# A change to a kernel

A Trainium2 kernel in Tile. Each change is traced through the code before it is run; then its result is given, and at the end why.

## The inputs

From the reference program:

~~~python
D_MODEL = 1024
BATCH = 1
SEQ = 512
DEPTH = 2
N_MIXERS = 2
N_A = (DEPTH + 1) // 2
N_B = DEPTH // 2
HG_HEAD_DIM = 128
HG_HEADS = D_MODEL // HG_HEAD_DIM
HG_DIM = HG_HEADS * HG_HEAD_DIM
HG_CHUNK = 64
D_INNER = 2 * D_MODEL
SSM_HEAD_DIM = 64
SSM_HEADS = D_INNER // SSM_HEAD_DIM
SSM_GROUPS = 8
SSM_HPG = SSM_HEADS // SSM_GROUPS
SSM_STATE = 128
SSM_CONV = 5
SSD_CHUNK = 128
GN = SSM_GROUPS * SSM_STATE
CONV_DIM = D_INNER + 2 * GN
B_PROJ = 2 * D_INNER + 2 * GN + 2 * SSM_HEADS
D_FF = ((8 * D_MODEL // 3 + 255) // 256) * 256
FFN_CONV = 3
EPS = 1e-6
kernel_name = "hgrn2_mamba2_convglu_bidir_hybrid"
_first_inputs = setup_inputs
_narrow_inputs = setup_inputs
~~~

The reference program's inputs, by name, type and shape:

~~~text
x: float32 [1, 512, 1024]
norm1_w: float32 [2, 1024]
norm2_w: float32 [2, 1024]
a_w_in: float32 [1, 1024, 5120]
a_lb_logits: float32 [3, 1024]
a_norm_w: float32 [1, 128]
a_w_out: float32 [1, 1024, 1024]
b_w_in: float32 [1, 1024, 6208]
b_conv_w: float32 [1, 5, 4096]
b_conv_b: float32 [1, 4096]
b_dt_bias: float32 [1, 2, 32]
b_a_log: float32 [1, 2, 32]
b_d_skip: float32 [1, 32]
b_norm_w: float32 [1, 2048]
b_w_out: float32 [1, 2048, 1024]
ffn_w_in: float32 [2, 1024, 5632]
ffn_conv_w: float32 [2, 3, 2816]
ffn_conv_b: float32 [2, 2816]
ffn_w_out: float32 [2, 2816, 1024]
final_norm_w: float32 [1024]
~~~

## The kernel

This version passes the check below. Parts that the changes do not touch are left out, as marked.

~~~python
# ... lines 1 to 3 stand in the diff
from concourse import mybir
from concourse._compat import with_exitstack
from concourse.masks import make_identity
F32 = mybir.dt.float32
F32R = mybir.dt.float32r
I32 = mybir.dt.int32
U8 = mybir.dt.uint8
AF = mybir.ActivationFunctionType
ALU = mybir.AluOpType
PSUM = bass.MemoryType.PSUM
DRAM = bass.MemoryType.DRAM
P = 128
T = 512
NB = T // P
D = 1024
ND = D // P
EPS = 1e-6
HGH = 8
DI = 2048
NG = 8
# ... lines 24 to 29 stand in the diff
    return bass.AP(tensor=ap.tensor, offset=ap.offset + offset, ap=[ap.ap[0], *dims])
@with_exitstack
def tile_trunk(ctx: ExitStack, tc: tile.TileContext, x, norm1_w, norm2_w, a_w_in, a_lb_logits, a_norm_w, a_w_out,
               b_w_in, b_conv_w, b_conv_b, b_dt_bias, b_a_log, b_d_skip, b_norm_w, b_w_out,
               ffn_w_in, ffn_conv_w, ffn_conv_b, ffn_w_out, final_norm_w, out):
    nc = tc.nc
    V, A, G, PE = nc.vector, nc.scalar, nc.gpsimd, nc.tensor
    cst = ctx.enter_context(tc.tile_pool(name="cst", bufs=1))
    wp = ctx.enter_context(tc.tile_pool(name="wp", bufs=2))
    ps = ctx.enter_context(tc.tile_pool(name="ps", bufs=3, space=PSUM))
    dram = ctx.enter_context(tc.tile_pool(name="dram", bufs=1, space=DRAM))
    def proj_ps():
        return ps.tile([P, T], F32, tag="pp", name="pp", bufs=3)
    def misc_ps():
        return ps.tile([P, T], F32, tag="pm", name="pm", bufs=5)
    ident = cst.tile([P, P], F32, name="ident")
    make_identity(nc, ident)
# ... lines 47 to 50 left out
    h = [cst.tile([P, T], F32, name=f"h{d}") for d in range(ND)]
    uhi = [cst.tile([P, T], F32R, name=f"uhi{d}") for d in range(ND)]
    ulo = [cst.tile([P, T], F32R, name=f"ulo{d}") for d in range(ND)]
    rbc = cst.tile([P, T], F32, name="rbc")
    ssum = cst.tile([P, T], F32, name="ssum")
    rtok = cst.tile([P, NB], F32, name="rtok")
    xp_ctx = ExitStack()
    xpool = xp_ctx.enter_context(tc.tile_pool(name="inp", bufs=1, reuse_waits="tile"))
    xt = xpool.tile([P, 4, NB, 256], F32, name="xt")
    for c in range(4):
        nc.sync.dma_start(xt[:, c], x[0, :, c * 256:(c + 1) * 256].rearrange("(b p) f -> p b f", p=P))
    masks = {}
    colp = cst.tile([P, 4, P], F32, name="colp")
    with tc.tile_pool(name="init", bufs=1, reuse_waits="tile") as ip:
        rows = ip.tile([P, 4, P], F32, name="rows")
        def rowload(g, r, src):
            n = src.shape[0]
            nc.scalar.dma_start(rows[r:r + n, g, :], src)
            return (g, r)
        W_N1 = rowload(0, 0, norm1_w.rearrange("l (d p) -> (l d) p", p=P))
        W_N2 = rowload(0, 16, norm2_w.rearrange("l (d p) -> (l d) p", p=P))
        W_FN = rowload(0, 32, final_norm_w.rearrange("(d p) -> d p", p=P))
# ... lines 73 to 82 left out
        for g, n in enumerate((113, 128, 98, 110)):
            pt = misc_ps()
            PE.transpose(pt[:, :n], rows[:n, g, :], ident[:n, :n])
            V.tensor_copy(colp[:, g, :n], pt[:, :n])
        def col(w, i):
            return colp[:, w[0], w[1] + i:w[1] + i + 1]
# ... lines 89 to 98 left out
        for i, l in enumerate((l0, l1, l2)):
            V.tensor_tensor(lex[:, i, :], l, lmx, ALU.subtract)
        A.activation(fl(lex), fl(lex), AF.Exp)
        V.tensor_tensor(lsm, lex[:, 0, :], lex[:, 1, :], ALU.add)
        V.tensor_tensor(lsm, lsm, lex[:, 2, :], ALU.add)
        V.reciprocal(lsm, lsm)
        V.tensor_tensor(lb, lex[:, 0, :], lsm, ALU.mult)
        V.tensor_scalar(olb, lb, -1.0, 1.0, ALU.mult, ALU.add)
# ... lines 107 to 109 left out
        G.iota(ti, pattern=[[1, P]], base=0, channel_multiplier=0)
        xf = ip.tile([P, P], F32, name="xf")
        ge = ip.tile([P, P], F32, name="ge")
        mU = cst.tile([P, P], U8, name="mU")
        V.tensor_tensor(mU, si, ti, ALU.is_le)
        V.tensor_tensor(si, si, ti, ALU.bitwise_xor)
        V.tensor_copy(xf, si)
        masks[0] = cst.tile([P, P], U8, name="m0")
        V.tensor_scalar(masks[0], xf, 0.0, None, ALU.is_equal)
        for m in (2, 4, 8, 16, 32):
            masks[m] = cst.tile([P, P], U8, name=f"m{m}")
            V.tensor_scalar(ge, xf, float(m), None, ALU.is_ge)
            V.scalar_tensor_tensor(masks[m], xf, float(2 * m), ge, ALU.is_lt, ALU.mult)
    def pv(p):
# ... lines 124 to 158 stand in the diff
    def weave(fill, jobs):
        todo = sorted(((t, i) for i, (_, times) in enumerate(jobs) for t in times), reverse=True)
        t = 0.0
        for c in fill:
            t += c
            while todo and todo[-1][0] <= t:
                next(jobs[todo.pop()[1]][0], None)
        while todo:
            next(jobs[todo.pop()[1]][0], None)
    def even(a, b, n):
        return [a + (b - a) * i / n for i in range(n)]
    def run(g):
# ... lines 171 to 179 stand in the diff
        else:
            sq = tmp.tile([P, T], F32, tag="pr", name="sq", bufs=2)
            A.activation(sq, h[d], AF.Square)
            V.tensor_tensor(ssum, ssum, sq, ALU.add)
    def stats(tmp, bc=True):
# ... lines 185 to 192 stand in the diff
            for b in range(NB):
                V.tensor_scalar(dg[:, b * P:(b + 1) * P], ident, rtok[:, b:b + 1], None, ALU.mult)
# ... lines 195 to 230 stand in the diff
        ylo = [pool.tile([P, T], F32R, name=f"ylo{i}") for i in range(HGH)]
        def t2k(tag, bufs, name=None):
            return pool.tile([P, T], F32, tag=tag, name=name or tag, bufs=bufs)
# ... lines 234 to 244 stand in the diff
                A.activation(s, t, AF.Sigmoid)
# ... lines 246 to 276 stand in the diff
                t = t2k("pr", 2)
                V.tensor_tensor(t, p, rbc, ALU.mult)
                s = t2k("sg_", 1)
                A.activation(s, t, AF.Sigmoid)
                g.append(t2k("g", 3))
                V.tensor_tensor(g[i], t, s, ALU.mult)
        def mix(hd):
            q, F, v, g = heads[hd]
            i = hd % 2
            KF, QB, QF, KB = range(4)
            kq = pool.tile([P, 4, T], F32, tag="kq", name="kq", bufs=2)
            A.activation(kq[:, KF, :], F[:, 0, :], AF.Copy, scale=-1.0, bias=1.0)
            A.activation(kq[:, KB, :], F[:, 1, :], AF.Copy, scale=-1.0, bias=1.0)
            V.tensor_tensor(kq[:, QF, :], q, F[:, 0, :], ALU.mult)
            V.tensor_tensor(kq[:, QB, :], q, F[:, 1, :], ALU.mult)
            at0, at1 = t2k("at0", 2), t2k("at1", 1)
            at2 = pool.tile([P, NB, 256], F32, tag="at2", name="at2", bufs=1)
            diag = pv(at0)
# ... lines 295 to 298 left out
            ks = t2k("km", 2)
            V.tensor_tensor(ks, kq[:, KF, :], kq[:, KB, :], ALU.add)
            p0 = misc_ps()
            for b in range(NB):
                bs = slice(b * P, b * P + P)
                PE.matmul(p0[:, bs], ks[:, bs], q[:, bs], start=True, stop=True)
            yield
            tot = F
            m = 1
            while m < P:
                n2 = T // (2 * m)
                if m < 64:
                    km = t2k("km", 2)
                    A.copy(km.rearrange("p (a b c) -> p a b c", b=2, c=m),
                           view(kq, 0, [[2 * m, n2], [3 * T + m, 2], [1, m]]))
                    pl = misc_ps()
                    for b in range(NB):
                        bs = slice(b * P, b * P + P)
                        qm = view(kq, T + b * P, [[2 * m, P // (2 * m)], [T + m, 2], [1, m]])
                        PE.matmul(pl[:, bs], km[:, bs], qm, start=True, stop=True)
                    if m == 1:
                        A.copy(diag, pv(pl))
                        V.copy_predicated(diag, bmask(masks[0]), pv(p0))
                    else:
                        V.copy_predicated(diag, bmask(masks[m]), pv(pl))
                else:
                    pl = misc_ps()
                    for b in range(NB):
                        PE.matmul(pl[0:64, b * P + 64:b * P + 128], kq[:, KF, b * P:b * P + 64],
                                  kq[:, QF, b * P + 64:b * P + 128], start=True, stop=True)
                        PE.matmul(pl[64:128, b * P:b * P + 64], kq[:, KB, b * P + 64:b * P + 128],
                                  kq[:, QB, b * P:b * P + 64], start=True, stop=True)
                    A.copy(pv(at0[0:64])[:, :, 64:128], pv(pl[0:64])[:, :, 64:128])
                    A.copy(pv(at0[64:128])[:, :, 0:64], pv(pl[64:128])[:, :, 0:64])
                w = T // m
                def tv(half):
                    return view(tot, half, [[w, 2], [2, n2], [0, m]])
                qk2 = view(kq, QF * T + m, [[T, 2], [2 * m, n2], [1, m]])
                kq1 = view(kq, 0, [[T, 2], [2 * m, n2], [1, m]])
# ... lines 338 to 340 left out
                V.tensor_tensor(nt, view(tot, 0, [[w, 2], [2, n2]]), view(tot, 1, [[w, 2], [2, n2]]), ALU.mult)
                tot = nt
                m *= 2
                yield
            pl = misc_ps()
            for s in range(NB):
                t = s ^ 1
                a, c = (KF, QF) if s < t else (KB, QB)
                PE.matmul(pl[:, s * P:(s + 1) * P], kq[:, a, s * P:(s + 1) * P], kq[:, c, t * P:(t + 1) * P],
                          start=True, stop=True)
            A.copy(at1, pl)
            yield
            for off, tb in ((QF * T + 3 * P, 2), (0, 1)):
                e = view(kq, off, [[T, 2], [1, P]])
                V.tensor_tensor(e, e, view(tot, tb, [[NB, 2], [0, P]]), ALU.mult)
            for half in range(2):
                pl = misc_ps()
                a, c = ((KF, QF), (KB, QB))[half]
                o = 256 * (1 - half)
                for b in range(2):
                    s = 2 * half + b
                    PE.matmul(pl[:, b * 256:(b + 1) * 256], kq[:, a, s * P:(s + 1) * P], kq[:, c, o:o + 256],
                              start=True, stop=True)
                A.copy(fl(at2[:, 2 * half:2 * half + 2, :]), pl)
                yield
            po = misc_ps()
            for t in range(NB):
                for s in range(NB):
                    PE.matmul(po[:, t * P:(t + 1) * P], at(s, t), v[:, s, i * P:(i + 1) * P],
                              start=s == 0, stop=s == NB - 1)
            on = t2k("on", 1)
            ss = pool.tile([P, NB], F32, tag="ss", name="ss", bufs=2)
            for t in range(NB):
                A.activation(on[:, t * P:(t + 1) * P], po[:, t * P:(t + 1) * P], AF.Square, accum_out=ss[:, t:t + 1])
            V.tensor_scalar(ss, ss, 1.0 / P, EPS, ALU.mult, ALU.add)
            rs = pool.tile([P, NB], F32, tag="rs", name="rs", bufs=2)
            G.tensor_tensor(rs, ss, nhalf, ALU.pow)
            for t in range(NB):
                A.activation(on[:, t * P:(t + 1) * P], po[:, t * P:(t + 1) * P], AF.Copy, scale=rs[:, t:t + 1])
            yield
            pt = misc_ps()
            for t in range(NB):
                PE.transpose(pt[:, t * P:(t + 1) * P], on[:, t * P:(t + 1) * P], ident)
            y = t2k("y", 1)
            V.scalar_tensor_tensor(y, pt, col(W_AN, 0), g[i], ALU.mult, ALU.mult)
            A.copy(yhi[hd], y)
            V.tensor_tensor(ylo[hd], y, yhi[hd].bitcast(F32), ALU.subtract)
            yield
# ... lines 389 to 447 stand in the diff
            return pool.tile([P, T], F32, tag=tag, name=tag, bufs=bufs)
        col_t = pool.tile([P, NB, NR], F32, name="col_t")
        ec_t = pool.tile([P, NB, NR], F32, name="ec_t")
        dec_t = pool.tile([P, NB, NR], F32, name="dec_t")
        dt_t = pool.tile([P, NB, NR], F32, name="dt_t")
        al_b = pool.tile([P, NR, NB], F32, name="al_b")
        dsk = pool.tile([P, NH], F32, name="dsk")
# ... lines 455 to 514 stand in the diff
            V.memset(t[:, T + 2:T + 4], 0.0)
        def conv(p, i, ch, tag, bufs):
            t = xp[i % 2]
            V.tensor_tensor(t[:, 2:T + 2], p, rbc, ALU.mult)
            c = t2k(tag, bufs)
            A.activation(c, t[:, 0:T], AF.Identity, scale=convcol(0, ch), bias=col(W_CB, ch))
            for k in range(1, 5):
# ... lines 522 to 543 stand in the diff
                z.append(t2k("sz", 2))
                for b in range(2):
                    bs = slice(b * 256, (b + 1) * 256)
                    A.activation(z[c][:, bs], p[:, bs], AF.Silu, scale=rtok[:, 2 * c + b:2 * c + b + 1])
        def h4(ap):
            return ap.rearrange("p n (h e) -> p n h e", e=64)
        def mix(g):
            sb, sc, sx0, sx1, z = groups[g]
            hs = 4 * g
            b_t = pool.tile([P, NB, P], F32, tag="bt", name="bt", bufs=1)
            pt = misc_ps()
            for b in range(NB):
                PE.transpose(pt[:, b * P:(b + 1) * P], sb[:, b * P:(b + 1) * P], ident)
            A.copy(fl(b_t), pt)
            pcb = misc_ps()
            for b in range(NB):
                bs = slice(b * P, (b + 1) * P)
                PE.matmul(pcb[:, bs], sb[:, bs], sc[:, bs], start=True, stop=True)
            cb = t2k("cb", 1)
            A.copy(cb, pcb)
            yield
            x_t = pool.tile([P, NB, 256], F32, tag="xt", name="xt", bufs=1)
            for c in range(2):
                pt = misc_ps()
                for b in range(2):
                    for i, sx in enumerate((sx0, sx1)):
                        o = b * 256 + i * P
                        tb = 2 * c + b
                        PE.transpose(pt[:, o:o + P], sx[:, tb * P:(tb + 1) * P], ident)
                A.copy(fl(x_t[:, 2 * c:2 * c + 2, :]), pt)
            yield
            def hv(t, c0, n, dr):
                return t[:, c0:c0 + n, dr * NH + hs:dr * NH + hs + 4].unsqueeze(3).to_broadcast([P, n, 4, 64])
            xds = []
            for dr in range(2):
                xd = pool.tile([P, 3, 256], F32, tag="xd", name="xd", bufs=2)
                V.tensor_tensor(h4(xd), h4(x_t[:, dr:dr + 3, :]), hv(dec_t, dr, 3, dr), ALU.mult)
                xds.append(xd)
            hin = []
            for dr in range(2):
                yield
# ... lines 585 to 593 stand in the diff
                        prev = order[n - 1]
                        r0 = dr * NH + hs
                        e = al_b[:, r0:r0 + 4, dr + c].unsqueeze(2).to_broadcast([P, 4, 64])
                        V.tensor_tensor(hi[:, c, :].rearrange("p (h e) -> p h e", e=64),
                                        hi[:, prev, :].rearrange("p (h e) -> p h e", e=64), e, ALU.mult)
                        V.tensor_tensor(hi[:, c, :], hi[:, c, :], dst, ALU.add)
                hin.append(hi)
            cd = pool.tile([P, NB], F32, tag="cd", name="cd", bufs=2)
            th = t2k("th", 1)
            for b in range(NB):
                bs = slice(b * P, (b + 1) * P)
                V.scalar_tensor_tensor(th[:, bs], cb[:, bs], 1.0, ident, ALU.mult, ALU.mult, accum_out=cd[:, b:b + 1])
            dx = pool.tile([P, NB, 4], F32, tag="dx", name="dx", bufs=2)
            V.tensor_tensor(dx, dt_t[:, :, NH + hs:NH + hs + 4], cd.unsqueeze(2).to_broadcast([P, NB, 4]), ALU.mult)
            V.tensor_tensor(dx, dx, dsk[:, hs:hs + 4].unsqueeze(1).to_broadcast([P, NB, 4]), ALU.add)
            y = pool.tile([P, NB, 256], F32, tag="y", name="y", bufs=1)
            V.tensor_tensor(h4(y), h4(x_t), dx.unsqueeze(3).to_broadcast([P, NB, 4, 64]), ALU.mult)
            py = [misc_ps(), misc_ps()]
            for j in range(4):
                hd = hs + j
                e2 = []
                for dr in range(2):
                    r = t2k("R", 4)
                    nc.sync.dma_start(r, ac_d[dr * NH + hd:dr * NH + hd + 1, :].to_broadcast([P, T]))
                    e = t2k(f"E{dr}", 2)
                    for b in range(NB):
                        bs = slice(b * P, (b + 1) * P)
                        A.activation(e[:, bs], r[:, bs], AF.Identity, bias=col_t[:, b, dr * NH + hd:dr * NH + hd + 1])
                    e2.append(e)
                V.copy_predicated(pv(e2[1]), bmask(mU), pv(e2[0]))
                w = e2[0]
                A.activation(e2[1], e2[1], AF.Exp)
                V.tensor_tensor(w, e2[1], cb, ALU.mult)
                yield
                for b in range(NB):
                    o = (b % 2) * 256 + j * 64
                    PE.matmul(py[b // 2][:, o:o + 64], w[:, b * P:(b + 1) * P], x_t[:, b, j * 64:(j + 1) * 64],
                              start=True, stop=True)
                dr, c0 = j // 2, 2 * (j % 2)
                cs = [c for c in range(c0, c0 + 2) if (c > 0 if dr == 0 else c < NB - 1)]
                po = misc_ps()
                for i, c in enumerate(cs):
                    PE.matmul(po[:, i * 256:(i + 1) * 256], sc[:, c * P:(c + 1) * P],
                              hin[dr][:, c - 1 if dr == 0 else c, :], start=True, stop=True)
                k = len(cs)
                t = t2k("pr", 2)
                tv = t.rearrange("p (n f) -> p n f", f=256)[:, 0:k, :]
                V.tensor_tensor(h4(tv), h4(po.rearrange("p (n f) -> p n f", f=256)[:, 0:k, :]),
                                hv(ec_t, cs[0], k, dr), ALU.mult)
                V.tensor_tensor(y[:, cs[0]:cs[0] + k, :], y[:, cs[0]:cs[0] + k, :], tv, ALU.add)
            ss = pool.tile([P, NB], F32, tag="ss", name="ss", bufs=2)
            for c in range(2):
                yv = fl(y[:, 2 * c:2 * c + 2, :])
                V.tensor_tensor(yv, yv, py[c], ALU.add)
                V.tensor_tensor(yv, yv, z[c], ALU.mult)
                for b in range(2):
                    bs = slice(b * 256, (b + 1) * 256)
                    A.activation(z[c][:, bs], yv[:, bs], AF.Square, accum_out=ss[:, 2 * c + b:2 * c + b + 1])
            V.tensor_scalar(ss, ss, 1.0 / 256, EPS, ALU.mult, ALU.add)
            rs = pool.tile([P, NB], F32, tag="rs", name="rs", bufs=2)
            G.tensor_tensor(rs, ss, nhalf, ALU.pow)
            for b in range(NB):
                A.activation(y[:, b, :], y[:, b, :], AF.Copy, scale=rs[:, b:b + 1])
            yield
            yield
            yield
            yield
            yhi, ylo = [], []
            for i in range(2):
                yhi.append(pool.tile([P, T], F32R, tag="yh", name="yh", bufs=6))
                ylo.append(pool.tile([P, T], F32R, tag="yl", name="yl", bufs=6))
                pt = misc_ps()
                for b in range(NB):
                    PE.transpose(pt[:, b * P:(b + 1) * P], y[:, b, i * P:(i + 1) * P], ident)
                n = col(W_BN, 2 * g + i)
                A.activation(yhi[i], pt, AF.Copy, scale=n)
                V.scalar_tensor_tensor(ylo[i], pt, n, yhi[i].bitcast(F32), ALU.mult, ALU.subtract)
            ys[g] = (yhi, ylo)
# ... lines 672 to 678 stand in the diff
                yield from proj_group(g)
                if 2 <= g < 6:
                    if g % 2 == 0:
                        part = out_part(g - 2, g, None)
                    for c in part:
                        yield c
                        left[g] -= c
                        if left[g] <= 0:
                            break
# ... lines 688 to 718 stand in the diff
_OUTS = [((1, 512, 1024), 'float32')]
def kernel(**inputs):
    import numpy as _np
    import concourse.bacc as _bacc
    import concourse.tile as _tile
    from concourse import mybir as _mybir
    from concourse.bass_utils import run_bass_kernel_spmd as _run
    nc = _bacc.Bacc("TRN2", target_bir_lowering=False, num_devices=1)
    arrays, args = {}, []
    for name in _INS:
        a = _np.ascontiguousarray(inputs[name])
        arrays[f"in_{name}_dram"] = a
        args.append(nc.dram_tensor(f"in_{name}_dram", a.shape, _mybir.dt.from_np(a.dtype), kind="ExternalInput").ap())
    for i, (shape, dtype) in enumerate(_OUTS):
        dt = _mybir.dt.from_np(_np.dtype(dtype))
        args.append(nc.dram_tensor(f"out_{i}_dram", shape, dt, kind="ExternalOutput").ap())
# ... lines 735 to 737 left out
    got = tuple(r.results[0][f"out_{i}_dram"] for i in range(len(_OUTS)))
    return got[0]
~~~

## The check

Each version is built for the chip and then run in the instruction-level simulator with its race detector on. The run must end, and the outputs must be finite and agree with the reference within bounds. A version can fail by a data race, a semaphore race, a deadlock, NaN or inf, wrong values, a read of memory that it has not written, or a refusal by the build. The simulator fills memory that was never written with NaN and refuses most reads of bytes that still belong to an earlier tile. Tile gives a tile its slot at its first write; tiles of one tag take their slots in the order in which the code first writes them, while other ready work may be reordered; a deadlock over slots is found when the kernel is built.

## Change 1, to the kernel above

~~~diff
--- before.py
+++ after.py
@@ -1,3 +1,4 @@
+from collections import deque
 from contextlib import ExitStack
 import concourse.bass as bass
 import concourse.tile as tile
@@ -24,6 +25,8 @@
 NH = 32
 DFF = 2816
 NFF = DFF // P
+FHALF = (12, 10)
+ARTANH = (0.11619523831039165, 0.1085165786592581, 0.14296291676788242, 0.19999850679099573, 0.33333333668798704)
 def fl(t):
     return t.rearrange("p a b -> p (a b)")
 def view(ap, offset, dims):
@@ -124,35 +127,58 @@
         return p.rearrange("p (a b) -> p a b", b=P)
     def bmask(m):
         return m.unsqueeze(1).to_broadcast([P, NB, P])
-    def slab(parts, nk):
-        whi = wp.tile([P, 8, 256], F32R, tag="whi", name="whi")
-        wlo = wp.tile([P, 8, 256], F32R, tag="wlo", name="wlo")
+    plan, ready = deque(), deque()
+    def want(key, parts, nk):
         for k0 in range(0, nk, 4):
-            k1 = min(nk, k0 + 4)
-            raw = wp.tile([P, 4, 256], F32, tag="raw", name="raw", bufs=3)
-            c0 = 0
-            for src in parts:
-                n = src.shape[1]
-                nc.sync.dma_start(raw[:, :k1 - k0, c0:c0 + n], src[k0 * P:k1 * P].rearrange("(k p) c -> p k c", p=P))
-                c0 += n
-            r = raw[:, :k1 - k0, :c0]
-            A.copy(whi[:, k0:k1, :c0], r)
-            V.tensor_tensor(wlo[:, k0:k1, :c0], r, whi[:, k0:k1, :c0].bitcast(F32), ALU.subtract)
-        return whi, wlo
+            plan.append((key, [x[k0 * P:min(nk, k0 + 4) * P] for x in parts]))
+    def want_out(key, w_out, k0, nk):
+        for c in range(4):
+            want((key, c), [w_out[k0 * P:(k0 + nk) * P, c * 256:(c + 1) * 256]], nk)
+    def piece(parts):
+        nk = parts[0].shape[0] // P
+        raw = wp.tile([P, 4, 256], F32, tag="raw", name="raw", bufs=3)
+        c0 = 0
+        for src in parts:
+            n = src.shape[1]
+            nc.sync.dma_start(raw[:, :nk, c0:c0 + n], src.rearrange("(k p) c -> p k c", p=P))
+            c0 += n
+        hi = wp.tile([P, 4, 256], F32R, tag="whi", name="whi", bufs=4)
+        lo = wp.tile([P, 4, 256], F32R, tag="wlo", name="wlo", bufs=4)
+        r = raw[:, :nk, :c0]
+        A.copy(hi[:, :nk, :c0], r)
+        V.tensor_tensor(lo[:, :nk, :c0], r, hi[:, :nk, :c0].bitcast(F32), ALU.subtract)
+        return hi, lo
+    def take(key, ahead=2):
+        got = []
+        while (ready or plan) and (ready[0][0] if ready else plan[0][0]) == key:
+            if not ready:
+                k, parts = plan.popleft()
+                ready.append((k, piece(parts)))
+            got.append(ready.popleft()[1])
+        assert got, key
+        while plan and len(ready) < ahead:
+            k, parts = plan.popleft()
+            ready.append((k, piece(parts)))
+        def part(i, k, c0, n=P):
+            return got[k // 4][i][:, k % 4, c0:c0 + n]
+        return part
     def mm3(dst, lhi, llo, rhi, rlo, start, stop):
         PE.matmul(dst, lhi, rhi, start=start, stop=False)
         PE.matmul(dst, lhi, rlo, start=False, stop=False)
         PE.matmul(dst, llo, rhi, start=False, stop=stop)
     def proj_ch(p, w, c0):
+        yield from proj_chs([(p, w, c0)])
+    def proj_chs(ps):
         for k in range(ND):
-            mm3(p, w[0][:, k, c0:c0 + P], w[1][:, k, c0:c0 + P], uhi[k], ulo[k], k == 0, k == ND - 1)
+            for p, w, c0 in ps:
+                mm3(p, w(0, k, c0), w(1, k, c0), uhi[k], ulo[k], k == 0, k == ND - 1)
             if k % 2:
-                yield 2
+                yield 2 * len(ps)
     def proj_tok(p, w, blks):
         for i, b in enumerate(blks):
             bs = slice(b * P, b * P + P)
             for k in range(ND):
-                mm3(p[:, i * 256:(i + 1) * 256], uhi[k][:, bs], ulo[k][:, bs], w[0][:, k, :], w[1][:, k, :],
+                mm3(p[:, i * 256:(i + 1) * 256], uhi[k][:, bs], ulo[k][:, bs], w(0, k, 0, 256), w(1, k, 0, 256),
                     k == 0, k == ND - 1)
                 if k % 4 == 3:
                     yield 2
@@ -171,9 +197,11 @@
         for _ in g:
             pass
     def prep(d, w, tmp):
+        split(d, w)
+        squares(d, tmp)
+    def split(d, w):
         A.activation(uhi[d], h[d], AF.Copy, scale=col(w, d))
         V.scalar_tensor_tensor(ulo[d], h[d], col(w, d), uhi[d].bitcast(F32), ALU.mult, ALU.subtract)
-        squares(d, tmp)
     def squares(d, tmp):
         if d == 0:
             A.activation(ssum, h[d], AF.Square)
@@ -185,8 +213,10 @@
         pst = misc_ps()
         for b in range(NB):
             PE.matmul(pst[:, b:b + 1], ssum[:, b * P:(b + 1) * P], ones[:, 0:1], start=True, stop=True)
+        scales(tmp, pst[:, 0:NB], bc)
+    def scales(tmp, sums, bc=True):
         ms = tmp.tile([P, NB], F32, tag="ms", name="ms", bufs=2)
-        V.tensor_scalar(ms, pst[:, 0:NB], 1.0 / D, EPS, ALU.mult, ALU.add)
+        V.tensor_scalar(ms, sums, 1.0 / D, EPS, ALU.mult, ALU.add)
         G.tensor_tensor(rtok, ms, nhalf, ALU.pow)
         if bc:
             dg = tmp.tile([P, T], F32, tag="pr", name="dg", bufs=2)
@@ -195,36 +225,66 @@
             pb = misc_ps()
             PE.matmul(pb, ones, dg, start=True, stop=True)
             A.copy(rbc, pb)
-    def out_proj(w_out, k0, yhi, ylo, after):
+    def out_proj(key, yhi, ylo, after):
         nk = len(yhi)
         for c in range(4):
-            ws = []
-            for s in range(0, nk, 8):
-                n = min(8, nk - s)
-                r = (k0 + s) * P
-                ws.append((slab([w_out[r:r + n * P, c * 256:(c + 1) * 256]], n), s, n))
+            w = take((key, c))
             for i in range(2):
                 d = 2 * c + i
                 p = proj_ps()
-                for (whi, wlo), s, n in ws:
-                    for k in range(n):
-                        mm3(p, whi[:, k, i * P:(i + 1) * P], wlo[:, k, i * P:(i + 1) * P], yhi[s + k], ylo[s + k],
-                            s + k == 0, s + k == nk - 1)
-                        if k % 2:
-                            yield 2
+                for k in range(nk):
+                    mm3(p, w(0, k, i * P), w(1, k, i * P), yhi[k], ylo[k], k == 0, k == nk - 1)
+                    if k % 2:
+                        yield 2
                 V.tensor_tensor(h[d], h[d], p, ALU.add)
                 if after is not None:
                     after(d)
+    w_in = a_w_in[0]
+    for j in range(HGH // 2):
+        for i in range(5):
+            want(("a", j, i), [w_in[:, 1024 * i + 256 * j:1024 * i + 256 * (j + 1)]], ND)
+    want_out("ao0", a_w_out[0], 0, 6)
+    want_out("ao1", a_w_out[0], 6, 2)
+    def want_ffn(l):
+        w_in, f = ffn_w_in[l], 0
+        for n in FHALF:
+            for f0 in range(f, f + n, 2):
+                want((l, "g", f0), [w_in[:, f0 * P:f0 * P + 256]], ND)
+                want((l, "v", f0), [w_in[:, DFF + f0 * P:DFF + f0 * P + 256]], ND)
+            want_out((l, f), ffn_w_out[l], f, n)
+            f += n
+    want_ffn(0)
+    w_in = b_w_in[0]
+    for g in range(NG):
+        want(("bc", g), [w_in[:, 4096 + P * g:4096 + P * (g + 1)], w_in[:, 5120 + P * g:5120 + P * (g + 1)]], ND)
+        if g == 0:
+            want("dt", [w_in[:, 6208 - P:6208]], ND)
+        want(("x", g), [w_in[:, 2048 + 256 * g:2048 + 256 * (g + 1)]], ND)
+        want(("z", g), [w_in[:, 256 * g:256 * (g + 1)]], ND)
+        if 2 <= g < 6:
+            for c in ((0, 1), (2, 3))[g % 2]:
+                k = g - 2 - g % 2
+                want((("bo", k), c), [b_w_out[0][2 * k * P:(2 * k + 4) * P, c * 256:(c + 1) * 256]], 4)
+    want_out(("bo", 4), b_w_out[0], 8, 4)
+    want_out(("bo", 6), b_w_out[0], 12, 2)
+    want_out(("bo", 7), b_w_out[0], 14, 2)
+    want_ffn(1)
     for d in range(ND):
         px = misc_ps()
         for b in range(NB):
             PE.transpose(px[:, b * P:(b + 1) * P], xt[:, d // 2, b, (d % 2) * P:(d % 2 + 1) * P], ident)
         V.tensor_copy(h[d], px)
-        prep(d, W_N1, xpool)
-    stats(xpool)
+        split(d, W_N1)
+    sq = xpool.tile([P, 256], F32, name="sq")
+    sqs = xpool.tile([P, 4, NB], F32, name="sqs")
+    for c in range(4):
+        for b in range(NB):
+            A.activation(sq, xt[:, c, b, :], AF.Square, accum_out=sqs[:, c, b:b + 1])
+    for c in range(1, 4):
+        V.tensor_tensor(sqs[:, 0, :], sqs[:, 0, :], sqs[:, c, :], ALU.add)
+    scales(xpool, sqs[:, 0, :])
     xp_ctx.close()
     def hgrn2():
-        w_in = a_w_in[0]
         st = ExitStack()
         pool = st.enter_context(tc.tile_pool(name="hg", bufs=1, reuse_waits="tile"))
         yhi = [pool.tile([P, T], F32R, name=f"yhi{i}") for i in range(HGH)]
@@ -234,11 +294,16 @@
         heads = {}
         def proj_pair(j):
             q, F = [], []
-            wq = slab([w_in[:, 256 * j:256 * (j + 1)]], 8)
-            wf = slab([w_in[:, 1024 + 256 * j:1024 + 256 * (j + 1)]], 8)
+            pq, pf = [proj_ps(), proj_ps()], [None, None]
+            wq = take(("a", j, 0))
+            if j == 0:
+                wf = take(("a", j, 1))
+                pf = [misc_ps(), misc_ps()]
+                yield from proj_chs([(pp, w, i * P) for pair, w in ((pq, wq), (pf, wf)) for i, pp in enumerate(pair)])
             for i in range(2):
-                p = proj_ps()
-                yield from proj_ch(p, wq, i * P)
+                p = pq[i]
+                if j > 0:
+                    yield from proj_ch(p, wq, i * P)
                 t = t2k("pr", 2)
                 V.tensor_tensor(t, p, rbc, ALU.mult)
                 s = t2k("sg_", 1)
@@ -246,31 +311,34 @@
                 q.append(t2k("q", 3))
                 V.tensor_tensor(q[i], t, s, ALU.mult)
                 F.append(pool.tile([P, 2, T], F32, tag="F", name="F", bufs=2))
-            def gate(i, dr, w):
-                p = proj_ps()
-                yield from proj_ch(p, w, i * P)
+            def gate(i, dr, w, p=None):
+                if p is None:
+                    p = proj_ps()
+                    yield from proj_ch(p, w, i * P)
                 t = t2k("pr", 2)
                 V.tensor_tensor(t, p, rbc, ALU.mult)
                 A.activation(t, t, AF.Sigmoid)
                 hd = 2 * j + i
                 V.tensor_scalar(F[i][:, dr, :], t, olb[:, hd:hd + 1], lb[:, hd:hd + 1], ALU.mult, ALU.add)
+            if j > 0:
+                wf = take(("a", j, 1))
             for i in range(2):
-                yield from gate(i, 0, wf)
-            wb = slab([w_in[:, 2048 + 256 * j:2048 + 256 * (j + 1)]], 8)
+                yield from gate(i, 0, wf, pf[i])
+            wb = take(("a", j, 2))
             for i in range(2):
                 yield from gate(i, 1, wb)
             g = []
             v = pool.tile([P, NB, 256], F32, tag="v", name="v", bufs=2)
             for i in range(2):
                 heads[2 * j + i] = (q[i], F[i], v, g)
-            wv = slab([w_in[:, 3072 + 256 * j:3072 + 256 * (j + 1)]], 8)
+            wv = take(("a", j, 3))
             for c in range(2):
                 p = proj_ps()
                 yield from proj_tok(p, wv, (2 * c, 2 * c + 1))
                 for b in range(2):
                     A.activation(v[:, 2 * c + b, :], p[:, b * 256:(b + 1) * 256], AF.Copy,
                                  scale=rtok[:, 2 * c + b:2 * c + b + 1])
-            wg = slab([w_in[:, 4096 + 256 * j:4096 + 256 * (j + 1)]], 8)
+            wg = take(("a", j, 4))
             for i in range(2):
                 p = proj_ps()
                 yield from proj_ch(p, wg, i * P)
@@ -389,59 +457,67 @@
         def fill():
             for j in range(HGH // 2):
                 yield from proj_pair(j)
-            yield from out_proj(a_w_out[0], 0, yhi[:6], ylo[:6], None)
+            yield from out_proj("ao0", yhi[:6], ylo[:6], None)
         jobs = [(mix(i), even(*w, 13)) for i, w in enumerate((
             (50, 128), (90, 168), (130, 208), (170, 248), (210, 284), (250, 316), (290, 336), (318, 352)))]
         with tc.manual_schedule(engines={mybir.EngineType.PE}):
             weave(fill(), jobs)
-        run(out_proj(a_w_out[0], 6, yhi[6:], ylo[6:], lambda d: prep(d, (W_N2[0], W_N2[1]), pool)))
+        run(out_proj("ao1", yhi[6:], ylo[6:], lambda d: prep(d, (W_N2[0], W_N2[1]), pool)))
         stats(pool)
         st.close()
     def ffn(l, after, fin):
         st = ExitStack()
         pool = st.enter_context(tc.tile_pool(name="ffn", bufs=1, reuse_waits="tile"))
-        w_in, w_out = ffn_w_in[l], ffn_w_out[l]
         gp = [pool.tile([P, T + 2], F32, name=f"gp{i}") for i in range(2)]
         for g in gp:
             V.memset(g[:, 0:1], 0.0)
             V.memset(g[:, T + 1:T + 2], 0.0)
-        def unit(f, wg, wv, i):
-            p = proj_ps()
-            run(proj_ch(p, wg, i * P))
+        def gate(f, p):
             g = gp[f % 2]
             V.tensor_tensor(g[:, 1:T + 1], p, rbc, ALU.mult)
             c = pool.tile([P, T], F32, tag="c", name="c", bufs=2)
             A.activation(c, g[:, 0:T], AF.Identity, scale=col(W_FW[l], f), bias=col(W_FB, l * NFF + f))
             for k in (1, 2):
                 V.scalar_tensor_tensor(c, g[:, k:k + T], col(W_FW[l], k * NFF + f), c, ALU.mult, ALU.add)
-            s = pool.tile([P, T], F32, tag="s", name="s", bufs=2)
+            s = pool.tile([P, T], F32, tag="s", name="s", bufs=3)
             A.activation(s, c, AF.Silu)
             V.tensor_tensor(s, s, rbc, ALU.mult)
-            p = proj_ps()
-            run(proj_ch(p, wv, i * P))
+            return s
+        def val(s, p):
             V.tensor_tensor(s, s, p, ALU.mult)
             yh = pool.tile([P, T], F32R, tag="yh", name="yh", bufs=13)
             yl = pool.tile([P, T], F32R, tag="yl", name="yl", bufs=13)
             A.copy(yh, s)
             V.tensor_tensor(yl, s, yh.bitcast(F32), ALU.subtract)
             return yh, yl
+        def proj(w, i):
+            p = proj_ps()
+            run(proj_ch(p, w, i * P))
+            return p
         f = 0
-        for n, aft in ((12, None), (10, lambda d: after(d, pool))):
+        for n, aft in zip(FHALF, (None, lambda d: after(d, pool))):
             ys = []
             f0 = f
             while f < f0 + n:
-                wg = slab([w_in[:, f * P:f * P + 256]], 8)
-                wv = slab([w_in[:, DFF + f * P:DFF + f * P + 256]], 8)
+                wg = take((l, "g", f))
+                if f == 0:
+                    wv = take((l, "v", f))
+                    pg, pv = [proj_ps(), proj_ps()], [misc_ps(), misc_ps()]
+                    run(proj_chs([(p, w, i * P) for pair, w in ((pg, wg), (pv, wv)) for i, p in enumerate(pair)]))
+                    gs = [gate(f + i, pg[i]) for i in range(2)]
+                else:
+                    gs = [gate(f + i, proj(wg, i)) for i in range(2)]
+                    wv = take((l, "v", f))
+                    pv = [None, None]
                 for i in range(2):
-                    ys.append(unit(f + i, wg, wv, i))
+                    ys.append(val(gs[i], proj(wv, i) if pv[i] is None else pv[i]))
                 f += 2
-            run(out_proj(w_out, f0, [y[0] for y in ys], [y[1] for y in ys], aft))
+            run(out_proj((l, f0), [y[0] for y in ys], [y[1] for y in ys], aft))
         fin(pool)
         st.close()
     def mamba():
         st = ExitStack()
         pool = st.enter_context(tc.tile_pool(name="mb", bufs=1, reuse_waits="tile"))
-        w_in = b_w_in[0]
         H0, H1 = 64, 128
         NR = 2 * NH
         def t2k(tag, bufs):
@@ -455,60 +531,6 @@
         ac_d = dram.tile([NR, T], F32, name="ac_d")
         al_d = dram.tile([NR, NB], F32, name="al_d")
         nc.gpsimd.dma_start(dsk, b_d_skip.to_broadcast([P, NH]))
-        wd = slab([w_in[:, 6208 - P:6208]], 8)
-        p = proj_ps()
-        run(proj_ch(p, wd, 0))
-        def r64(tag, bufs=2):
-            return t2k(tag, bufs)[H0:H1]
-        bias = pool.tile([P, 1], F32, name="dtb")[H0:H1]
-        alog = pool.tile([P, 1], F32, name="alog")[H0:H1]
-        nc.gpsimd.dma_start(bias, b_dt_bias[0].rearrange("a (b c) -> (a b) c", c=1))
-        nc.gpsimd.dma_start(alog, b_a_log[0].rearrange("a (b c) -> (a b) c", c=1))
-        na = pool.tile([P, 1], F32, name="na")[H0:H1]
-        A.activation(na, alog, AF.Exp)
-        V.tensor_scalar(na, na, -1.0, None, ALU.mult)
-        x1, e, s, s2, acc = r64("sx"), r64("sz"), r64("th", 1), r64("pr"), r64("cb", 1)
-        V.tensor_tensor(x1, p[H0:H1], rbc[H0:H1], ALU.mult)
-        V.tensor_scalar(x1, x1, bias, None, ALU.add)
-        A.activation(e, x1, AF.Abs)
-        A.activation(e, e, AF.Exp, scale=-1.0)
-        V.tensor_scalar(s, e, 2.0, None, ALU.add)
-        V.reciprocal(s, s)
-        V.tensor_tensor(s, s, e, ALU.mult)
-        V.tensor_tensor(s2, s, s, ALU.mult)
-        V.tensor_scalar(acc, s2, 1.0 / 19, None, ALU.mult)
-        for k in (17, 15, 13, 11, 9, 7, 5, 3):
-            V.scalar_tensor_tensor(acc, acc, 1.0 / k, s2, ALU.add, ALU.mult)
-        V.scalar_tensor_tensor(s, acc, 1.0, s, ALU.add, ALU.mult)
-        V.tensor_scalar(x1, x1, 0.0, None, ALU.max)
-        dt = r64("sc")
-        V.scalar_tensor_tensor(dt, s, 2.0, x1, ALU.mult, ALU.add)
-        la, cu, on = r64("E0"), r64("E1"), r64("R", 4)
-        V.tensor_scalar(la, dt, na, None, ALU.mult)
-        V.memset(on, 1.0)
-        V.tensor_scalar(e, dt, 1e-38, None, ALU.max)
-        A.activation(e, e, AF.Ln)
-        for b in range(NB):
-            bs = slice(b * P, (b + 1) * P)
-            V.tensor_tensor_scan(cu[0:NH, bs], on[0:NH, bs], la[0:NH, bs], 0.0, ALU.mult, ALU.add)
-            rev = [[-1, P]]
-            V.tensor_tensor_scan(view(cu[NH:NR], b * P + P - 1, rev), on[NH:NR, bs],
-                                 view(la[NH:NR], b * P + P - 1, rev), 0.0, ALU.mult, ALU.add)
-        al = pool.tile([P, NB], F32, name="al")[H0:H1]
-        V.tensor_copy(al[0:NH], view(cu[0:NH], P - 1, [[P, NB]]))
-        V.tensor_copy(al[NH:NR], view(cu[NH:NR], 0, [[P, NB]]))
-        nc.sync.dma_start(ac_d, cu)
-        nc.sync.dma_start(al_d, al)
-        nc.sync.dma_start(al_b, al_d.rearrange("(o a) b -> o a b", o=1).to_broadcast([P, NR, NB]))
-        V.tensor_tensor(e, e, cu, ALU.subtract)
-        for src, dst, fn in ((cu, ec_t, AF.Exp), (e, col_t, AF.Copy), (dt, dt_t, AF.Copy)):
-            pt = misc_ps()
-            for b in range(NB):
-                PE.transpose(pt[:, b * NR:(b + 1) * NR], src[:, b * P:(b + 1) * P], ident[H0:H1, H0:H1])
-            A.activation(fl(dst), pt[:, 0:NB * NR], fn)
-        V.tensor_tensor(dec_t, col_t, al_b.rearrange("p r b -> p b r"), ALU.add)
-        A.activation(fl(dec_t), fl(dec_t), AF.Exp)
-        A.activation(fl(al_b), fl(al_b), AF.Exp)
         xp = [pool.tile([P, T + 4], F32, name=f"xp{i}") for i in range(2)]
         for t in xp:
             V.memset(t[:, 0:2], 0.0)
@@ -522,22 +544,87 @@
                 V.scalar_tensor_tensor(c, t[:, k:k + T], convcol(k, ch), c, ALU.mult, ALU.add)
             A.activation(c, c, AF.Silu)
             return c
+        def r64(tag, bufs=2):
+            return t2k(tag, bufs)[H0:H1]
+        def steps(x1):
+            bias = pool.tile([P, 1], F32, name="dtb")[H0:H1]
+            alog = pool.tile([P, 1], F32, name="alog")[H0:H1]
+            nc.gpsimd.dma_start(bias, b_dt_bias[0].rearrange("a (b c) -> (a b) c", c=1))
+            nc.gpsimd.dma_start(alog, b_a_log[0].rearrange("a (b c) -> (a b) c", c=1))
+            na = pool.tile([P, 1], F32, name="na")[H0:H1]
+            A.activation(na, alog, AF.Exp)
+            V.tensor_scalar(na, na, -1.0, None, ALU.mult)
+            e, s, s2, acc = r64("sz"), r64("th", 1), r64("pr"), r64("E1")
+            V.tensor_scalar(x1, x1, bias, None, ALU.add)
+            A.activation(e, x1, AF.Abs)
+            A.activation(e, e, AF.Exp, scale=-1.0)
+            V.tensor_scalar(s, e, 2.0, None, ALU.add)
+            V.reciprocal(s, s)
+            V.tensor_tensor(s, s, e, ALU.mult)
+            V.tensor_tensor(s2, s, s, ALU.mult)
+            V.tensor_scalar(acc, s2, ARTANH[0], None, ALU.mult)
+            for k in ARTANH[1:]:
+                V.scalar_tensor_tensor(acc, acc, k, s2, ALU.add, ALU.mult)
+            V.scalar_tensor_tensor(s, acc, 1.0, s, ALU.add, ALU.mult)
+            V.tensor_scalar(x1, x1, 0.0, None, ALU.max)
+            dt = r64("E0")
+            V.scalar_tensor_tensor(dt, s, 2.0, x1, ALU.mult, ALU.add)
+            la, cu, on = r64("R", 4), r64("R", 4), r64("R", 4)
+            V.tensor_scalar(la, dt, na, None, ALU.mult)
+            V.memset(on, 1.0)
+            V.tensor_scalar(e, dt, 1e-38, None, ALU.max)
+            A.activation(e, e, AF.Ln)
+            for b in range(NB):
+                bs = slice(b * P, (b + 1) * P)
+                V.tensor_tensor_scan(cu[0:NH, bs], on[0:NH, bs], la[0:NH, bs], 0.0, ALU.mult, ALU.add)
+                rev = [[-1, P]]
+                V.tensor_tensor_scan(view(cu[NH:NR], b * P + P - 1, rev), on[NH:NR, bs],
+                                     view(la[NH:NR], b * P + P - 1, rev), 0.0, ALU.mult, ALU.add)
+            al = pool.tile([P, NB], F32, name="al")[H0:H1]
+            V.tensor_copy(al[0:NH], view(cu[0:NH], P - 1, [[P, NB]]))
+            V.tensor_copy(al[NH:NR], view(cu[NH:NR], 0, [[P, NB]]))
+            nc.sync.dma_start(ac_d, cu)
+            nc.sync.dma_start(al_d, al)
+            nc.sync.dma_start(al_b, al_d.rearrange("(o a) b -> o a b", o=1).to_broadcast([P, NR, NB]))
+            V.tensor_tensor(e, e, cu, ALU.subtract)
+            yield
+            for src, dst, fn in ((cu, ec_t, AF.Exp), (e, col_t, AF.Copy), (dt, dt_t, AF.Copy)):
+                pt = misc_ps()
+                for b in range(NB):
+                    PE.transpose(pt[:, b * NR:(b + 1) * NR], src[:, b * P:(b + 1) * P], ident[H0:H1, H0:H1])
+                A.activation(fl(dst), pt[:, 0:NB * NR], fn)
+            V.tensor_tensor(dec_t, col_t, al_b.rearrange("p r b -> p b r"), ALU.add)
+            A.activation(fl(dec_t), fl(dec_t), AF.Exp)
+            A.activation(fl(al_b), fl(al_b), AF.Exp)
         groups = {}
         def proj_group(g):
-            wbc = slab([w_in[:, 4096 + P * g:4096 + P * (g + 1)], w_in[:, 5120 + P * g:5120 + P * (g + 1)]], 8)
+            wbc = take(("bc", g))
             r = []
+            pd = None
             for i, (tag, bufs, ch) in enumerate((("sb", 1, 16 + g), ("sc", 2, 24 + g))):
                 p = proj_ps()
-                yield from proj_ch(p, wbc, i * P)
+                if g == 0 and i == 0:
+                    pd = proj_ps()
+                    wd = take("dt")
+                    yield from proj_chs([(p, wbc, 0), (pd, wd, 0)])
+                else:
+                    yield from proj_ch(p, wbc, i * P)
                 r.append(conv(p, i, ch, tag, bufs))
-            wx = slab([w_in[:, 2048 + 256 * g:2048 + 256 * (g + 1)]], 8)
+                if pd is not None and i == 0:
+                    x1 = r64("cb", 1)
+                    V.tensor_tensor(x1, pd[H0:H1], rbc[H0:H1], ALU.mult)
+            wx = take(("x", g))
             for i in range(2):
                 p = proj_ps()
                 yield from proj_ch(p, wx, i * P)
                 r.append(conv(p, i, 2 * g + i, "sx", 2))
+                if g == 0 and i == 0:
+                    step0 = steps(x1)
+                    next(step0)
+                    groups["steps"] = step0
             z = []
             groups[g] = (*r, z)
-            wz = slab([w_in[:, 256 * g:256 * (g + 1)]], 8)
+            wz = take(("z", g))
             for c in range(2):
                 p = proj_ps()
                 yield from proj_tok(p, wz, (2 * c, 2 * c + 1))
@@ -585,9 +672,11 @@
                 hi = pool.tile([P, 3, 256], F32, tag=f"hin{dr}", name="hin", bufs=1)
                 pa, pb = misc_ps(), misc_ps()
                 order = (0, 1, 2) if dr == 0 else (2, 1, 0)
+                dsts = (pa[:, 0:256], pa[:, 256:512], pb[:, 0:256])
+                for dst, c in zip(dsts, order):
+                    PE.matmul(dst, b_t[:, dr + c, :], xds[dr][:, c, :], start=True, stop=True)
                 for n, c in enumerate(order):
-                    dst = (pa[:, 0:256], pa[:, 256:512], pb[:, 0:256])[n]
-                    PE.matmul(dst, b_t[:, dr + c, :], xds[dr][:, c, :], start=True, stop=True)
+                    dst = dsts[n]
                     if n == 0:
                         A.copy(hi[:, c, :], dst)
                     else:
@@ -672,7 +761,7 @@
             yield
         ys = {}
         def out_part(g0, g1, after):
-            return out_proj(b_w_out[0], 2 * g0, [y for g in range(g0, g1) for y in ys[g][0]],
+            return out_proj(("bo", g0), [y for g in range(g0, g1) for y in ys[g][0]],
                             [y for g in range(g0, g1) for y in ys[g][1]], after)
         def fill():
             for g in range(NG):
@@ -688,31 +777,47 @@
             yield from out_part(4, 6, None)
             yield from out_part(6, 7, None)
         left = {2: 16, 3: 99, 4: 16, 5: 99}
-        jobs, t = [], 0
+        def step_columns():
+            run(groups["steps"])
+            yield
+        jobs, t = [(step_columns(), [56])], 8
         for g in range(NG):
-            jobs.append((mix(g), [t + o for o in (35, 42, 44, 48, 51, 56, 61, 66, 71, 74, 77, 80, 88)]))
+            late = 16 if g == 0 else 0
+            jobs.append((mix(g), [t + late + o for o in (35, 42, 44, 48, 51, 56, 61, 66, 71, 74, 77, 80, 88)]))
             t += 64 if 2 <= g < 6 else 48
         with tc.manual_schedule(engines={mybir.EngineType.PE}):
             weave(fill(), jobs)
         run(out_part(7, 8, lambda d: prep(d, (W_N2[0], W_N2[1] + 8), pool)))
         stats(pool)
         st.close()
+    ot = []
+    def out_tile(d, pool):
+        squares(d, pool)
+        A.activation(h[d], h[d], AF.Copy, scale=col(W_FN, d))
+        if d == 0:
+            ot.extend(misc_ps() for _ in range(NB))
+        if d < 4:
+            for b in range(NB):
+                PE.transpose(ot[b][:, d * P:(d + 1) * P], h[d][:, b * P:(b + 1) * P], ident)
     def final(pool):
         stats(pool, bc=False)
-        for d in range(ND):
-            V.tensor_scalar(h[d], h[d], col(W_FN, d), None, ALU.mult)
+        ot.extend(proj_ps() for _ in range(3))
+        ot.append(misc_ps())
         for b in range(NB):
-            o = pool.tile([P, D], F32, tag="o", name="o", bufs=2)
-            for c in range(2):
-                pt = misc_ps()
-                for i in range(4):
-                    PE.transpose(pt[:, i * P:(i + 1) * P], h[4 * c + i][:, b * P:(b + 1) * P], ident)
-                A.activation(o[:, c * T:(c + 1) * T], pt, AF.Copy, scale=rtok[:, b:b + 1])
-            nc.sync.dma_start(out[0, b * P:(b + 1) * P, :], o)
+            for d in range(4, ND):
+                PE.transpose(ot[4 + b][:, (d - 4) * P:(d - 3) * P], h[d][:, b * P:(b + 1) * P], ident)
+        for i, p in enumerate(ot):
+            o = pool.tile([P, T], F32, tag="o", name="o", bufs=8)
+            b = i % NB
+            if i % 2:
+                A.activation(o, p, AF.Copy, scale=rtok[:, b:b + 1])
+            else:
+                V.tensor_scalar(o, p, rtok[:, b:b + 1], None, ALU.mult)
+            nc.sync.dma_start(out[0, b * P:(b + 1) * P, i // NB * T:(i // NB + 1) * T], o)
     hgrn2()
     ffn(0, lambda d, pool: prep(d, (W_N1[0], W_N1[1] + 8), pool), stats)
     mamba()
-    ffn(1, squares, final)
+    ffn(1, out_tile, final)
 _INS = ['x', 'norm1_w', 'norm2_w', 'a_w_in', 'a_lb_logits', 'a_norm_w', 'a_w_out', 'b_w_in', 'b_conv_w', 'b_conv_b',
         'b_dt_bias', 'b_a_log', 'b_d_skip', 'b_norm_w', 'b_w_out', 'ffn_w_in', 'ffn_conv_w', 'ffn_conv_b',
         'ffn_w_out', 'final_norm_w']
~~~

### Trace

1. Diff in order.
 - Imports: `deque`, `FHALF`, five `ARTANH` coefficients.
 - `slab` becomes `want`/`piece`/`take`. Tags `whi`/`wlo` go from 2 tiles [P,8,256] to 4 tiles [P,4,256]; `raw` stays at 3.
 - `proj_chs` interleaves several outputs. `prep` is split into `split` and `squares`, `stats` gains `scales`, `out_proj` takes a key.
 - The plan is filled, and the first norm sums `xt` directly.
 - HGRN: pair 0 runs q and f together, with `pf` in tag `pm`.
 - FFN: gates run before values, `s` bufs=3, first unit fused.
 - Mamba: `steps` moves into group 0, tags `cb`, `sz`, `E0`, `E1`, `R`; the `hin` matmuls are grouped; job times shift.
 - Final: `ot` holds eight PSUM banks, `o` has 8 tiles of [P,T].

2. Does the plan order match the takes? HGRN wants ("a",j,0..4) and takes 0,1,2,3,4, for j=0 too. ao0 covers rows 0-5, ao1 rows 6-7. FFN half one: g,v for f=0,2..10, then ((l,0),c); half two starts at 12 and covers 10. Mamba: bc0, dt, x0, z0; at g=2 k=0 with c=0,1; at g=3 k=0 with c=2,3; g=4,5 use k=2. `out_part(g-2,g)` uses key ("bo",g-2), and nk=4 costs 8 per c, so `left[2]=16` breaks on the last yield of c=1, before `take` of c=2. The tail keys 4, 6, 7 have rows 8, 12, 14, equal to 2*g0. Every `assert got` holds.

3. Piece indexing: `got[k // 4][i][:, k % 4, c0:c0 + n]`. For nk=6 the pieces hold 4 and 2 slices, for 10 they hold 4,4,2; k=9 gives piece 2, slice 1, which was written. For dt only columns 0-127 are written, and `w(0,k,0)` reads 128. No unwritten byte is read.

4. Can prefetch deadlock over `whi`? HGRN j=0: `take` of q gives pieces 0,1 and prefetches 2,3; `take` of f then issues pieces 4,5 before any q matmul appears in the code. Piece 4 needs piece 0's slot. The q/f matmuls need only pieces 0-3, `uhi`, `ulo` and four PSUM banks, all produced earlier. Only the copies to pieces 4,5 are held; the matmuls are ready work on another engine, and they release piece 0. First writes stay in code order. The same test for nk=12: three pieces taken plus two ahead is five on four slots; the fifth waits for piece 0, whose matmuls need only pieces 0-2. DVE adds that free `pp` are independent of the held piece and may go ahead. No cycle.

5. PSUM slots: 3 `pp` and 5 `pm` make 8 banks. HGRN j=0: two `pp`, two `pm`, before the first mix at 50. For j>0 `pq` is named early, but each tile gets its slot at its own first matmul. Interleaved groups in `proj_chs` sit in separate tiles, hence separate banks, so `start` of one clears no bits of another, as the Trainium skill's PSUM page describes for a zero region.

6. First norm: `sqs[:, c, b]` accumulates 256 features of token block b; three adds make 1024. `scales` multiplies by 1/D, fills `rtok` and, through `dg`, `rbc`. The tokens sit on partitions as `rtok` wants. All twelve summed extra columns and the four first ones are written before being read.

7. Step sizes in Mamba: s = e/(2+e), at most 1/3. Horner gives s2*(0.3333+s2*(0.2+s2*(0.14296+s2*(0.1085+0.1162*s2)))), then (acc+1)*s, doubled, plus max(x,0). That is 2·artanh with adjusted upper terms, near the series 1/3,1/5,1/7,1/9. At s2=1/9 the tail differences are tiny. Operands all start at partition 64; the scan halves keep their former starts.

8. Tag `sz`, bufs=2: `e`, z0, z1 of group 0. z1 needs e's slot, and e's last readers are the transposes in the second part of `steps`. Fill time for group 0: 16+8+8+8+8+8=56. The job at 56 fires on the last yield of `proj_tok` for c=1, before the z1 activation in code. So e is released by earlier PE work. `steps` was primed after sx0, at 32. Tag `cb`: x1's last read is in the first part; mix(0) writes `cb` at 59. `R` holds la, cu, on, with four slots. `dec_t`, `ec_t` and `col_t` are written at 56, before mix(0) reads them.

9. Shifted schedule: mix(0) at 59,66,68,72,75,80,85,90,95,98,101,104,112; mix(1) at 91,98,100,104,107,112... `cb` of mix(0) is last read at 90, mix(1) writes it at 91. `xt`: last read 95, rewritten 98. `hin`: read 95, rewritten from 104. `y` has bufs=1: mix(0) transposes it at 112, while mix(1) first writes y at 107. Does this close a loop? The held DVE write of y(1) waits for those transposes. PE work of mix(1) before them is only the `hin` matmuls; `py` of mix(1) is first written in its segment at 112, and the tie pops index 1, mix(0), first. The transposes need y(0), already scaled, and a `pm` slot freed by operations independent of y(1). So PE reaches them, and the inversion resolves. Later mixes end at t+88 against t+99 or later.

10. Are `ys` ready? ys[1] is set at 56+88=144, and `out_part(0,2)` starts at 152. ys[3] at 256 against 280; ys[5] at 384 against 456; ys[6] at 448 against 456. Dictionary reads succeed.

11. `hin` matmuls: pa columns 0-255 and 256-511 are each one complete group, then ACT and DVE read. The second `start` clears bits, not data. Tile orders same-bank engine accesses, so no bank conflict.

12. FFN: local `pv` hides the function `pv`, but `ffn` calls no such function. Two gates keep two `s` tiles, bufs=3; `gp[f % 2]` differs between them. Space rises by 2 KiB for `s` and 8 KiB for `o`. The printed FFN tiles come to roughly 86 KiB, `wp` 44, constants near 57: about 187 of 208 KiB, more than 5 away.

13. Final: `squares(d)` reads unscaled h before ACT scales it in place; the scaled tile is then transposed. ot[0..3] take four `pm`; `pst` takes the fifth and is released before ot[7]; ot[4..6] take three `pp` after the output projections. All eight are written over 512 columns: d=0..3 in the callback, d=4..7 in `final`. Output row block i%4, column half i//4 match. PSUM reads are on ACT and DVE only.

14. Lines for constants and `convcol` are left out; nothing above rests on changing them. The riskiest new access is the first write of y in mix(1) at 107, ahead of its predecessor's transposes at 112. It is closed by the tie order and by `py` being first written only after them; the prefetch of step 4 closes likewise. No fault was found, so a pass is forecast.

Verdict before the run: it passes the check (chance of passing: 83 in 100).

### Result

The version passed the check.

## Why change 1 passed

A near version deadlocked:

~~~text
DeadlockException: Deadlock detected!
Tile pm_12997 (needed by I-12998, InstMatmult from kernel.py::215) is waiting for a slot of tag 'pm' (without tag= or offset=, a tile's tag is its name) of pool 'ps' (bufs=5); all of that tag's slots are held by pm_12663, pm_12664, pm_12665, pm_12666, pm_12977.
If the tiles on a line above must be live at the same time, raise bufs= for their tag or give some of them another tag.
  line 840, in kernel: with _tile.TileContext(nc) as tc:
~~~

From that version to this one:

~~~diff
--- before.py
+++ after.py
@@ -801,10 +801,10 @@
                 PE.transpose(ot[b][:, d * P:(d + 1) * P], h[d][:, b * P:(b + 1) * P], ident)
     def final(pool):
+        stats(pool, bc=False)
+        ot.extend(proj_ps() for _ in range(3))
         ot.append(misc_ps())
-        ot.extend(proj_ps() for _ in range(3))
-        for d in range(4, ND):
-            for b in range(NB):
+        for b in range(NB):
+            for d in range(4, ND):
                 PE.transpose(ot[4 + b][:, (d - 4) * P:(d - 3) * P], h[d][:, b * P:(b + 1) * P], ident)
-        stats(pool, bc=False)
         for i, p in enumerate(ot):
             o = pool.tile([P, T], F32, tag="o", name="o", bufs=8)
~~~

The easiest place to break is the end of the second FFN. Tag `pm` has 5 slots. The `d == 0` call of `out_tile` adds four `misc_ps()` tiles to `ot`. Each is first written by a transpose there, and each keeps its slot until its copy into `o`. That copy needs `rtok`, which `stats(pool, bc=False)` produces through `pst`, itself a `pm` tile.

In the passing version `stats(pool, bc=False)` stands first in `final`. `pst` takes the fifth slot, and `V.tensor_scalar(ms, sums, ...)` reads it and frees it. `ot.append(misc_ps())` then takes that slot when it is first written. `ot[4]` to `ot[6]` use the three `pp` slots.

The near version transposed into the fifth `ot` tile of tag `pm` before calling `stats`. Its message lists pm_12663 to pm_12666, four consecutive tiles, and pm_12977 as holders. The waiting pm_12997 is needed by an `InstMatmult` at `kernel.py::215`. By the diff's line numbers that is `PE.matmul(pst[:, b:b + 1], ...)` in `stats`, so pm_12997 is `pst`. `pst` waited for an `ot` copy, and every copy waited for `rtok` from `pst`. The deciding rule comes from the code and the message: a tag's slots go out in first-write order, and a tile whose result frees the others must not come after they fill the tag. Tile finds this cycle while building, so that version gives no program.

On a chip. No chip run of this version is shown, and a pass in the simulator leaves that open.

The trace in hindsight. The forecast was right. Step 13 decided it: "`pst` takes the fifth and is released before ot[7]", which is exactly what the near version lacks.

Step 9 says "PE work of mix(1) before them is only the `hin` matmuls". The `sb` transposes and `pcb` matmuls at 91 and the `x_t` transposes at 98 also come before 112; they precede the `y` write, so the conclusion stands.

Step 10 says "ys[6] at 448 against 456". `out_part(4, 6, None)` costs 32 from 456, so `out_part(6, 7, None)` is reached at 488.

The pass settles, for the build, the slot doubts of steps 4, 8 and 9. Step 12's constants rest partly on left-out lines.

To carry over. When a change keeps several PSUM tiles open until a scale is known, count the tag's slots including the tile that computes the scale, and check that this tile is first written before the last slot is taken.
